# A change to a kernel

A Trainium2 kernel in Tile for eight cores. Each change is traced through the code before it is run; then its result is given, and at the end why.

## The inputs

From the reference program:

~~~python
D_MODEL = 1024
BATCH = 1
SEQ = 256
DEPTH = 2
GLA_HEADS = 4
GLA_DK = 128
GLA_DV = 128
GLA_LOWRANK = 16
GLA_GATE_NORM = 16.0
GLA_CHUNK = 64
MOBA_HEADS = 8
MOBA_HD = 64
MOBA_BLOCK = 256
MOBA_TOPK = 3
MOBA_QCHUNK = 64
ROPE_THETA = 10000.0
MLSTM_HEADS = 4
MLSTM_DQK = 64
MLSTM_DV = 128
MLSTM_CHUNK = 64
MLSTM_CONV = 4
D_FF = 4 * D_MODEL
N_BRANCH = 3
EPS = 1e-6
GLA_K = GLA_HEADS * GLA_DK
GLA_V = GLA_HEADS * GLA_DV
MOBA_W = MOBA_HEADS * MOBA_HD
MLSTM_QK = MLSTM_HEADS * MLSTM_DQK
MLSTM_V = MLSTM_HEADS * MLSTM_DV
IN_SPLITS = (GLA_K, GLA_K, GLA_V, GLA_V, GLA_LOWRANK,
             MOBA_W, MOBA_W, MOBA_W,
             MLSTM_QK, MLSTM_QK, MLSTM_V, MLSTM_V, MLSTM_HEADS, MLSTM_HEADS,
             N_BRANCH * D_MODEL)
D_IN = sum(IN_SPLITS)
kernel_name = "hybrid_gla_moba_mlstm_block"
_drawn_inputs = setup_float32
def setup_float32(seed: int = 0) -> dict:
    key = jax.random.key(0)
    ks = jax.random.split(key, 24)
    def nrm(k, shape, fan_in):
        return jax.random.normal(k, shape, jnp.float32) * (fan_in ** -0.5)
    def gain(k, shape):
        return 1.0 + 0.02 * jax.random.normal(k, shape, jnp.float32)
    f_bias = (jnp.linspace(3.0, 6.0, MLSTM_HEADS, dtype=jnp.float32)[None, :]
              + 0.1 * jax.random.normal(ks[10], (DEPTH, MLSTM_HEADS), jnp.float32))
    return {
        "x": jax.random.normal(ks[0], (BATCH, SEQ, D_MODEL), jnp.float32),
        "norm1_g": gain(ks[1], (DEPTH, D_MODEL)),
        "w_in": nrm(ks[2], (DEPTH, D_MODEL, D_IN), D_MODEL),
        "gla_a_up": nrm(ks[3], (DEPTH, GLA_LOWRANK, GLA_K), GLA_LOWRANK),
        "gla_a_b": 0.02 * jax.random.normal(ks[4], (DEPTH, GLA_K), jnp.float32),
        "gla_norm_g": gain(ks[5], (DEPTH, GLA_DV)),
        "moba_qn_g": gain(ks[6], (DEPTH, MOBA_HD)),
        "moba_kn_g": gain(ks[7], (DEPTH, MOBA_HD)),
        "mlstm_conv_w": nrm(ks[8], (DEPTH, MLSTM_CONV, 2 * MLSTM_QK), MLSTM_CONV),
        "mlstm_i_b": 0.1 * jax.random.normal(ks[9], (DEPTH, MLSTM_HEADS), jnp.float32),
        "mlstm_f_b": f_bias,
        "mlstm_norm_g": gain(ks[11], (DEPTH, MLSTM_DV)),
        "gate_b": 0.02 * jax.random.normal(ks[12], (DEPTH, N_BRANCH * D_MODEL), jnp.float32),
        "w_br_gla": nrm(ks[13], (DEPTH, GLA_V, D_MODEL), GLA_V),
        "w_br_moba": nrm(ks[14], (DEPTH, MOBA_W, D_MODEL), MOBA_W),
        "w_br_mlstm": nrm(ks[15], (DEPTH, MLSTM_V, D_MODEL), MLSTM_V),
        "w_out": nrm(ks[16], (DEPTH, D_MODEL, D_MODEL), D_MODEL),
        "norm2_g": gain(ks[17], (DEPTH, D_MODEL)),
        "w_ff1": nrm(ks[18], (DEPTH, D_MODEL, D_FF), D_MODEL),
        "w_ff2": nrm(ks[19], (DEPTH, D_FF, D_MODEL), D_FF),
    }
def setup_float32(seed=0):
    import zlib
    import numpy as np
    out = dict(_drawn_inputs(seed))
    spreads = {}
    factors = {'gla_a_b': 8.0,
     'gla_norm_g': 6.367,
     'moba_qn_g': 8.0,
     'moba_kn_g': 8.0,
     'mlstm_i_b': 8.0,
     'mlstm_norm_g': 7.184,
     'gate_b': 8.0}
    for name, (base, spread) in spreads.items():
        noise = np.random.default_rng([zlib.crc32(name.encode()), seed]).standard_normal(out[name].shape)
        drawn = base * np.exp(spread * noise) if base else spread * noise
        out[name] = __import__('jax').numpy.asarray(drawn.astype(out[name].dtype))
    for name, factor in factors.items():
        out[name] = (out[name] * factor).astype(out[name].dtype)
    return out
def setup_inputs():
    return {k: jnp.asarray(v).astype(jnp.bfloat16) for k, v in setup_float32(0).items()}
~~~

## The kernel

This version passes the check below. Parts that the changes do not touch are left out, as marked.

~~~python
import math
import numpy as np
import ml_dtypes
from concourse import bass, mybir
BF = mybir.dt.bfloat16
F32 = mybir.dt.float32
F32R = mybir.dt.float32r
AF = mybir.ActivationFunctionType
OP = mybir.AluOpType
AX = mybir.AxisListType
GR = [list(range(8))]
C8 = ("core_a", "core_b", "hbm")
# ... lines 13 to 24 left out
def _core_constants():
    cst = np.zeros((8, 128, 20), np.float32)
    t1 = np.zeros((8, 24, 129), np.float32)
    for c in range(8):
# ... lines 29 to 34 left out
        rows = np.zeros(128)
# ... lines 36 to 76 left out
def kernel(tc, ins, outs):
# ... lines 78 to 96 left out
    ):
        def ps(name, dt=F32):
            return pp.tile([128, 512 if dt == F32 else 1024], dt, tag="bank", name=name)
        def wt(shape, dt, name):
            return wp.tile(shape, dt, name=name)
        def at(shape, dt, name):
            return ap.tile(shape, dt, name=name)
        W = [dict() for _ in range(2)]
        w_in = ins["w_in"]
        def win(l, c0, n):
            return w_in[l][:, bass.ds(c0, n)].rearrange("(k p) n -> p k n", p=128)
        for l in range(2):
            w = W[l]
            w["low"] = wt([128, 8, 24], BF, f"wlow{l}")
            w["aup"] = wt([16, 128], BF, f"aup{l}")
            w["tok"] = wt([128, 8, 322], BF, f"wtok{l}")
            w["vg"] = wt([128, 8, 256], BF, f"wvg{l}")
# ... lines 114 to 116 left out
            w["bg"] = wt([128, 4, 128], BF, f"wbg{l}")
            w["bl"] = wt([128, 4, 128], BF, f"wbl{l}")
            w["bm"] = wt([128, 4, 128], BF, f"wbm{l}")
# ... lines 120 to 131 stand in the diff
            out = []
            if part == 0:
                out.append(eng.dma_start(out=w["tok"][:, :, 0:64], in_=win(l, pid * 64 + 2064, 64)))
                out.append(eng.dma_start(out=w["tok"][:, :, 64:128], in_=win(l, pid * 64 + 2576, 64)))
                out.append(eng.dma_start(out=w["tok"][:, :, 128:192], in_=win(l, pid * 64 + 3088, 64)))
            if part == 1:
                out.append(eng.dma_start(out=w["k"][:], in_=win(l, offk, 128)))
                out.append(eng.dma_start(out=w["q"][:], in_=win(l, offq, 128)))
            if part == 2:
                out.append(eng.dma_start(out=w["vg"][:, :, 0:128], in_=win(l, offv, 128)))
                out.append(eng.dma_start(out=w["vg"][:, :, 128:256], in_=win(l, offg, 128)))
            return out
        def load_gate(l, eng):
            w = W[l]
            return [eng.dma_start(out=w["gate"][:, :, br, :], in_=win(l, own + 5144 + br * 1024, 128)) for br in (0, 2, 1)]
        def load_mid(l, eng):
            w = W[l]
            return [
                eng.dma_start(out=w["bg"][:], in_=ins["w_br_gla"][l].rearrange("(k p) n -> p k n", p=128)),
                eng.dma_start(out=w["bl"][:], in_=ins["w_br_mlstm"][l].rearrange("(k p) n -> p k n", p=128)),
# ... lines 152 to 164 stand in the diff
        sy = nc.sync
        xtok = wt([128, 2, 1024], BF, "xtok")
        idb = wt([128, 128], BF, "idb")
# ... lines 168 to 177 stand in the diff
        half2 = (pid // 2) % 2
        offq = (1 - isM) * h4 * 128 + isM * (half2 * 128 + 3600)
        offk = (1 - isM) * (h4 * 128 + 512) + isM * (half2 * 128 + 3856)
        offv = h4 * 128 + isM * 3088 + 1024
        offg = h4 * 128 + isM * 3088 + 1536
        own = pid * 128
        g.dma_start(out=W[0]["aup"][:], in_=ins["gla_a_up"][0][:, bass.ds(h4 * 128, 128)])
        cst = wt([128, 152], F32, "cst")
        g.dma_start(out=cst[:], in_=d_cst[bass.ds(pid, 1), :, :].rearrange("a p f -> (a p) f"))
        t1 = cst[0:24, 20:149]
        sel = wt([6, 6, 128], BF, "sel")
        sy.dma_start(out=sel[:], in_=d_sel[:, :, :])
        load_front(0, sy, 0)
        rope = wt([128, 2, 3, 32], F32, "rope")
        sy.dma_start(out=rope[:].rearrange("p a b c -> p (a b c)"), in_=d_rope[:, :])
        rowa = wt([4, 128], BF, "rowa")
        v.memset(rowa[:], 0.0)
# ... lines 195 to 207 stand in the diff
        sy.dma_start(out=W[0]["q"][:], in_=win(0, offq, 128))
        load_front(0, sy, 2)
        cr = wt([13, 128], BF, "cr")
        def load_cr():
            g.dma_start(out=cr[0:2, :], in_=ins["norm2_g"][:, bass.ds(own, 128)])
            g.dma_start(out=cr[2:8, :], in_=ins["gate_b"].rearrange("l (br n) -> (l br) n", br=3)[:, bass.ds(own, 128)])
            g.dma_start(out=cr[8:10, :], in_=ins["gla_norm_g"][:, :])
            g.dma_start(out=cr[10:12, :], in_=ins["mlstm_norm_g"][:, :])
            g.dma_start(out=cr[12:13, :], in_=ins["norm1_g"][1:2, bass.ds(own, 128)])
        xown = wt([128, 2, 128], BF, "xown")
# ... lines 218 to 223 stand in the diff
        onesb = wt([128, 128], BF, "onesb")
        v.memset(onesb[:], 1.0)
# ... lines 226 to 229 left out
        rqk = wt([128, 2, 4, 64], F32R, "rqk")
        v.memset(rqk[:].bitcast(F32), 0.0)
        mhalf = wt([128, 4], F32, "mhalf")
        v.memset(mhalf[:], -0.5)
        qs = wt([128, 260], BF, "qs")
        ks = wt([128, 260], BF, "ks")
        v.memset(qs[:], 0.0)
# ... lines 237 to 243 left out
        wbank = pwm.tile([128, 256], F32, name="wbank")
        def warm(n):
# ... lines 246 to 262 stand in the diff
                for k in range(4):
                    pe.transpose(pt[0:24, k * 128:(k + 1) * 128], w["low"][:, z * 4 + k, :], idb[:])
                if z:
# ... lines 266 to 272 stand in the diff
                n = min(3, 8 - k0)
                pw = ps(f"pw{l}{k0}")
                for k in range(k0, k0 + n):
                    pe.matmul(pw[:, (k - k0) * 129:(k - k0 + 1) * 129], lhsT=lt[:, k * 128:(k + 1) * 128], rhs=gd[:], start=True, stop=True)
                dst = w["tok"][:, k0:k0 + n, 192:321]
                src = pw[:, 0:n * 129].rearrange("p (k e) -> p k e", e=129)
                if k0 == 3:
                    s.copy(dst, src)
                else:
                    v.tensor_copy(dst, src)
        xT = at([128, 2, 8, 128], BF, "xT")
# ... lines 284 to 289 stand in the diff
        rh = at([128, 2], F32, "rh")
        rg = at([128, 2], F32, "rg")
        erm = at([128, 2], F32, "erm")
        def rowscale():
            v.tensor_scalar(out=rm[:], in0=st[:], scalar1=1.0 / 1024, scalar2=EPS, op0=OP.mult, op1=OP.add)
            rpow = g.tensor_tensor(out=r[:], in0=rm[:], in1=mhalf[:, 0:2], op=OP.pow)
# ... lines 296 to 303 stand in the diff
                for b in range(2):
                    pe.transpose(pt[:, k * 256 + b * 128:k * 256 + b * 128 + 128], xtok[:, b, (hh * 2 + k) * 128:(hh * 2 + k + 1) * 128], idb[:])
            for k in range(2):
                kk = hh * 2 + k
                src = pt[:, k * 256:(k + 1) * 256].rearrange("p (b f) -> p b f", b=2)
                if k % 2:
# ... lines 310 to 315 stand in the diff
        v.tensor_copy(idf[:], idb[:])
        rows = {}
        def rows_a():
            bca = wt([128, 4, 128], F32, "bca")
            p = ps("pbca")
            for k in range(4):
                pe.matmul(p[:, k * 128:(k + 1) * 128], lhsT=sel[0:4, k, :], rhs=rowa[:], start=True, stop=True)
            s.copy(bca[:], p[:].rearrange("p (k f) -> p k f", k=4))
            rows["a"] = bca
        def rows_b():
            bcb = wt([128, 2, 128], F32, "bcb")
            p = ps("pbcb")
            for k in range(2):
                pe.matmul(p[:, k * 128:(k + 1) * 128], lhsT=sel[0:2, k, :], rhs=rowb[:], start=True, stop=True)
            s.activation(bcb[:, :, 0:64], p[:, 0:256].rearrange("p (k f) -> p k f", k=2)[:, :, 0:64], AF.Copy, scale=0.125)
            s.copy(bcb[:, :, 64:128], p[:, 0:256].rearrange("p (k f) -> p k f", k=2)[:, :, 64:128])
            rows["b"] = bcb
        def rows_conv():
            p = ps("pcb", BF)
            pe.transpose(p[:, 0:16], cb[:], idb[0:16, 0:16])
            c = wt([128, 16], F32, "colc")
            v.tensor_copy(c[:], p[:, 0:16])
            rows["conv"] = c
        def rows_r():
# ... lines 340 to 346 stand in the diff
            d, bca = cv[l], rows["a"]
            fi = wt([128, 1], F32, f"fi{l}")
            sc8 = wt([128, 8], F32, f"sc8{l}")
            yb = wt([128, 129], F32, f"yb{l}")
            v.tensor_tensor(out=sc8[:], in0=bca[:, 2 + l, 0:8], in1=cst[:, 9:17], op=OP.mult)
            v.tensor_reduce(out=yb[:, 128:129], in_=sc8[:, 0:4], axis=AX.X, op=OP.add)
            v.tensor_reduce(out=fi[:], in_=sc8[:, 4:8], axis=AX.X, op=OP.add)
            v.tensor_scalar(out=yb[:, 0:128], in0=bca[:, l, :], scalar1=cst[:, 17:18], scalar2=fi[:], op0=OP.mult, op1=OP.add)
            d["yb"] = yb
        def setup_conv(l, eng):
            d, col = cv[l], rows["conv"]
            cw = wt([128, 8], F32, f"cw{l}")
            eng.tensor_scalar(out=cw[:, 0:4], in0=col[:, l * 4:l * 4 + 4], scalar1=cst[:, 5:6], scalar2=None, op0=OP.mult)
            eng.tensor_scalar(out=cw[:, 4:8], in0=col[:, 8 + l * 4:12 + l * 4], scalar1=cst[:, 7:8], scalar2=None, op0=OP.mult)
            eng.tensor_tensor(out=cw[:, 3:4], in0=cw[:, 3:4], in1=cst[:, 6:7], op=OP.add)
            eng.tensor_tensor(out=cw[:, 7:8], in0=cw[:, 7:8], in1=cst[:, 8:9], op=OP.add)
            dg = wt([128, 8, 128], BF, f"dg{l}")
            d["dg"] = dg
            def build(ts, e):
                for t in ts:
                    if e is s:
                        s.activation(dg[:, t, :], idb[:], AF.Copy, scale=cw[:, t:t + 1])
                        continue
                    e.tensor_scalar(out=dg[:, t, :], in0=idb[:], scalar1=cw[:, t:t + 1], scalar2=None, op0=OP.mult)
            d["build"] = build
        def setup_rope(l):
            d = cv[l]
            TC = wt([128, 2, 2, 64], F32, f"TC{l}")
            TS = wt([128, 2, 2, 64], F32, f"TS{l}")
            gq = rows["b"][:, l, :].rearrange("p (w e) -> p w e", w=2)
            e = v if l == 0 else g
            e.tensor_tensor(
                out=TC[:].rearrange("p b w (h f) -> p b (w h) f", h=2),
                in0=rope[:, :, 0:1, :].to_broadcast([128, 2, 4, 32]),
                in1=rows["b"][:, l:l + 1, :].rearrange("p o (w f) -> p o w f", f=32).to_broadcast([128, 2, 4, 32]),
                op=OP.mult)
            for b in range(2):
                for h in range(2):
# ... lines 385 to 403 stand in the diff
        xres = at([128, 256], F32, "xres")
        def open_cc(outs_, sems, stream):
            cm = tc.collective(replica_groups=GR, shared_outs=outs_, sems=sems, stream=stream)
            return cm, cm.__enter__()
        def send(cc, z, dst, src, pattern="R p f -> S p R f", a2a=False, **kw):
            kw["rearrange" if a2a else "repeat"] = pattern
            return cc.remote_dma_broadcast_einops(dst, src, remote_sem=cc.sems[z], **kw)
        for l in range(2):
            w = W[l]
# ... lines 413 to 415 left out
            def row_mm(colt, name):
                p = ps(f"prb{name}{l}")
                for b in range(2):
                    pe.matmul(p[:, b * 128:(b + 1) * 128], lhsT=colt[:, b:b + 1].to_broadcast([128, 128]), rhs=idf[:], start=True, stop=True)
                o = at([128, 256], F32, f"row{name}")
                return o, p
            def proj(p, o, wk, k0=0, k1=8):
                for k in range(k0, k1):
                    pe.matmul(p[:, o:o + 256], lhsT=wk(k), rhs=xT[:, :, k, :], start=(k == 0), stop=(k == 7))
            rf = r[:].bitcast(F32)
            y = at([128, 2, 129], F32, "y")
            qkv = at([128, 2, 3, 64], F32, "qkv")
            mv = at([128, 2, 64], BF, "mv")
            sp = at([128, 2, 128], BF, "sp")
            sq = at([128, 64], F32, "sq")
            ss = at([128, 2, 2], F32, "ss")
            rn = at([128, 2, 2], F32, "rn")
            ro1 = at([128, 2, 2, 64], F32, "ro1")
            ro2 = at([128, 2, 2, 64], F32, "ro2")
            rk = at([128, 2, 64], F32, "rk")
            pQ = []
            pG = None
            if l == 0:
                rows_a()
# ... lines 440 to 445 stand in the diff
                    pe.matmul(p[:, 0:192], lhsT=xT[:, b, k, :], rhs=w["tok"][:, k, 0:192], start=(k == 0), stop=(k == 7))
                pQ.append(p)
# ... lines 448 to 455 stand in the diff
                        rows_conv()
# ... lines 457 to 496 stand in the diff
            pe.matmul(pM[:, 257:258], lhsT=tri[:, 0, :], rhs=sp[:, 1, 0:1], start=False, stop=True)
            pB = ps(f"pB{l}")
            pe.matmul(pB[:, 0:128], lhsT=sp[:, 0, :], rhs=tri[:, 1, :], start=True, stop=True)
# ... lines 500 to 531 stand in the diff
            s.activation(ek[:], pB[:, 0:256], AF.Exp, scale=cst[:, 1:2])
# ... lines 533 to 547 stand in the diff
                s.activation(D[:, b * 256:b * 256 + 128], DM[:, b, :], AF.Exp, scale=-1.0, bias=u[:, b:b + 1])
            qd = at([128, 256], BF, "qd")
            kd = at([128, 256], BF, "kd")
            qx = at([128, 128], BF, "qx")
# ... lines 552 to 572 stand in the diff
            pe.matmul(pS[:, 128:256], lhsT=kd[:, 0:128], rhs=qx[:], start=True, stop=True)
            pmc = ps(f"pmc{l}")
            for b in range(2):
                pe.matmul(pmc[:, b:b + 1], lhsT=M[0:1, b * 128:(b + 1) * 128], rhs=onesf[0:1, 0:1], start=True, stop=True)
            pvproj(1)
# ... lines 578 to 637 left out
            pOm = ps(f"pOm{l}")
            pe.matmul(pOm[0:64, 0:128], lhsT=mv[:, 0, :], rhs=PT[:, 0:128], start=True, stop=True)
            pe.matmul(pOm[0:64, 128:256], lhsT=mv[:, 0, :], rhs=PT[:, 128:256], start=True, stop=False)
            pe.matmul(pOm[0:64, 128:256], lhsT=mv[:, 1, :], rhs=PT[:, 256:384], start=False, stop=True)
            s.copy(yM[:], pOm[0:64, 0:256])
            incm = send(ccY, 2, yMall[:], yM[:], "R (p k) f -> S (R p) k f", sizes={"k": 4})
# ... lines 644 to 646 left out
            for b in range(2):
                p = ps(f"pY{l}{b}", BF)
# ... lines 649 to 657 stand in the diff
                ccY.wait_inc(ccY.sems[b], inc, acquire=[yall[:, b]])
            cmY.__exit__(None, None, None)
# ... lines 660 to 664 left out
            if l == 0:
                po = ps("pown", BF)
                for b in range(2):
                    pe.transpose(po[:, b * 128:(b + 1) * 128], xown[:, b, :], idb[:])
# ... lines 669 to 675 left out
            for b in range(2):
                sl = slice(b * 128, (b + 1) * 128)
# ... lines 678 to 682 left out
            for b in range(2):
                p = ps(f"pgl{l}{b}")
# ... lines 685 to 687 left out
                pgl.append(p)
            mt2 = at([128, 256], F32, "mt2")
            for b in range(2):
                sl = slice(b * 128, (b + 1) * 128)
                v.scalar_tensor_tensor(out=mix[:, sl], in0=tg[:, 1, sl], scalar=1.0, in1=pbm[b][:, 0:128], op0=OP.add, op1=OP.mult)
            for b in range(2):
                sl = slice(b * 128, (b + 1) * 128)
                v.scalar_tensor_tensor(out=mt[:, sl], in0=tg[:, 0, sl], scalar=1.0, in1=pgl[b][:, 0:128], op0=OP.add, op1=OP.mult)
                v.scalar_tensor_tensor(out=mt2[:, sl], in0=tg[:, 2, sl], scalar=1.0, in1=pgl[b][:, 128:256], op0=OP.add, op1=OP.mult)
# ... lines 697 to 702 stand in the diff
            cmX.__exit__(None, None, None)
# ... lines 704 to 711 stand in the diff
            px = []
            for b in range(2):
                sl = slice(b * 128, (b + 1) * 128)
                p = ps(f"px{l}{b}")
                for k in range(8):
                    pe.matmul(p[:, 0:128], lhsT=w["out"][:, k, :], rhs=mixall[:, b, k, :], start=(k == 0), stop=(k == 7))
                px.append(p)
                evx = v.scalar_tensor_tensor(out=xg[:, sl], in0=p[:, 0:128], scalar=d["g2h"][:], in1=xrg[:, sl], op0=OP.mult, op1=OP.add)
                inc = send(ccZ, b, xall[:, b], xg[:, sl])
            warm(6)
            for b in range(2):
# ... lines 723 to 731 stand in the diff
                    pe.matmul(p[:, b:b + 1], lhsT=sqt[:, b * 128:(b + 1) * 128], rhs=onesb[:, 0:1], start=True, stop=True)
                so = at([128, 2], F32, f"so{name}")
                ev = v.tensor_copy(so[:], p[:, 0:2])
                return so, ev
            def stat_sum(sa, name):
                t = at([128, 2], F32, f"stt{name}")
                v.tensor_reduce(out=t[:], in_=sa[:].rearrange("p r c -> p c r"), axis=AX.X, op=OP.add)
# ... lines 739 to 747 stand in the diff
            cmZ.__exit__(None, None, None)
            rec = at([128, 2, 8, 128], BF, "rec")
            cmF, ccF = open_cc([rec[:, 0], rec[:, 1]], 2, "f")
            hT = at([128, 2, 4, 128], BF, "hT")
            rl = at([128, 2, 4, 128], F32, "rl")
# ... lines 753 to 761 stand in the diff
            for b in range(2):
                for z in range(2):
                    p = ps(f"pu{l}{b}{z}")
                    for m in (2 * z, 2 * z + 1):
                        for k in range(8):
                            pe.matmul(p[:, (m % 2) * 128:(m % 2) * 128 + 128], lhsT=w["f1"][:, k, m * 128:(m + 1) * 128], rhs=xall[:, b, k, :], start=(k == 0), stop=(k == 7))
                    s.activation(rl[:, b, 2 * z:2 * z + 2, :], p[:, 0:256].rearrange("p (m f) -> p m f", m=2), AF.Relu)
                    v.tensor_tensor(out=hT[:, b, 2 * z:2 * z + 2, :], in0=rl[:, b, 2 * z:2 * z + 2, :], in1=rl[:, b, 2 * z:2 * z + 2, :], op=OP.mult)
                if b == 0:
                    st2 = stat_sum(sab, "b")
                    v.tensor_scalar(out=rrm[:], in0=st2[:], scalar1=1.0 / 1024, scalar2=EPS, op0=OP.mult, op1=OP.add)
# ... lines 773 to 775 left out
            def ff2(b, z):
                p = ps(f"pf{l}{b}{z}")
                for m in (2 * z, 2 * z + 1):
                    for k in range(4):
                        pe.matmul(p[:, (m % 2) * 128:(m % 2) * 128 + 128], lhsT=w["f2"][:, k, m * 128:(m + 1) * 128], rhs=hT[:, b, k, :], start=(k == 0), stop=(k == 3))
                dst = part[:, b, 2 * z:2 * z + 2, :]
                src = p[:, 0:256].rearrange("p (m f) -> p m f", m=2)
                return s.copy(dst, src) if z % 2 else v.tensor_copy(dst, src)
            for z in range(4):
                evp = ff2(0, z)
            inc = send(ccF, 0, rec[:, 0], part[:, 0], "R p S f -> S p R f", True)
            if l == 0:
# ... lines 788 to 793 stand in the diff
                fold_b(1, *folded)
                rrrow, prr = row_mm(rr, "rr")
                s.copy(rrrow[:], prr[:, 0:256])
            for b in range(2):
                ccF.wait_inc(ccF.sems[b], inc, acquire=[rec[:, b]])
            cmF.__exit__(None, None, None)
            x3 = at([128, 256], F32, f"x3{l}")
            if l == 0:
                xTn = at([128, 2, 8, 128], BF, "xTn")
# ... lines 803 to 825 stand in the diff
                def pend1(ccT=ccT, saa=saa, sqa=sqa, stat_cols=stat_cols):
                    so, ev = stat_cols(sqa, "a")
                    incs = send(ccT, 2, saa[:], so[:])
                    after(load_front(1, sy, 2), ev)
                    return incs
                def pend2(incs, ccT=ccT, cmT=cmT, saa=saa, stat_sum=stat_sum):
                    ccT.wait_inc(ccT.sems[2], incs, acquire=[saa[:]])
                    cmT.__exit__(None, None, None)
                    return stat_sum(saa, "a")
                xT = xTn
                xres = x3
            else:
# ... lines 838 to 846 left out
                for b in range(2):
# ... lines 848 to 851 left out
                    inc = send(ccO, b, oall[:, b], xz[:, b, :])
                for b in range(2):
                    ccO.wait_inc(ccO.sems[b], inc, acquire=[oall[:, b]])
# ... lines 855 to 857 left out
~~~

## The check

Each version is built for the chip and then run in the instruction-level simulator with its race detector on. The run must end, and the outputs must be finite and agree with the reference within bounds. A version can fail by a data race, a semaphore race, a deadlock, NaN or inf, wrong values, a read of memory that it has not written, or a refusal by the build. The simulator fills memory that was never written with NaN and refuses most reads of bytes that still belong to an earlier tile. Tile gives a tile its slot at its first write; tiles of one tag take their slots in the order in which the code first writes them, while other ready work may be reordered; a deadlock over slots is found when the kernel is built.

## Change 1, to the kernel above

~~~diff
--- before.py
+++ after.py
@@ -120,12 +120,11 @@
             w["out"] = wt([128, 8, 128], BF, f"wout{l}")
             w["f1"] = wt([128, 8, 512], BF, f"wf1{l}")
             w["f2"] = wt([128, 4, 1024], BF, f"wf2{l}")
-        def load_small(l, eng, eng2):
+        def load_small(l, eng):
             w = W[l]
             return [
                 eng.dma_start(out=w["low"][:, :, 0:16], in_=win(l, 2048, 16)),
                 eng.dma_start(out=w["low"][:, :, 16:24], in_=win(l, 5136, 8)),
-                eng2.dma_start(out=w["aup"][:], in_=ins["gla_a_up"][l][:, bass.ds(h4 * 128, 128)]),
             ]
         def load_front(l, eng, part):
             w = W[l]
@@ -152,13 +151,12 @@
                 eng.dma_start(out=w["bm"][:], in_=ins["w_br_moba"][l].rearrange("(p k) n -> p k n", p=128)),
                 eng.dma_start(out=w["out"][:], in_=ins["w_out"][l].rearrange("(p k) n -> p k n", p=128)),
             ]
-        def load_ff(l, eng, z):
-            w = W[l]
-            if z < 2:
-                h = slice(z * 4, z * 4 + 4)
-                return [eng.dma_start(out=w["f1"][:, h], in_=ins["w_ff1"][l].rearrange("(k p) n -> p k n", p=128)[:, h])]
-            c = slice((z - 2) * 512, (z - 1) * 512)
-            return [eng.dma_start(out=w["f2"][:, :, c], in_=ins["w_ff2"][l].rearrange("(k p) n -> p k n", p=128)[:, :, c])]
+        def load_f1(l, eng, zs):
+            src = ins["w_ff1"][l].rearrange("(k p) n -> p k n", p=128)
+            return [eng.dma_start(out=W[l]["f1"][:, 2 * z:2 * z + 2], in_=src[:, 2 * z:2 * z + 2]) for z in zs]
+        def load_f2(l, eng):
+            src = ins["w_ff2"][l].rearrange("(k p) n -> p k n", p=128)
+            return [eng.dma_start(out=W[l]["f2"][:, :, c * 512:c * 512 + 512], in_=src[:, :, c * 512:c * 512 + 512]) for c in range(2)]
         def after(dmas, event):
             for dma in dmas:
                 tc.add_manual_dep(dma.ins, event.ins.name, SYNC, reason="paced prefetch")
@@ -168,10 +166,10 @@
         ca = wt([16, 128], BF, "ca")
         sy.dma_start(out=xtok[:, 0, :], in_=x[0][0:128, :])
         s.dma_start(out=idb[:], in_=d_idb[:, :])
-        s.dma_start(out=xtok[:, 1, :], in_=x[0][128:256, :])
-        sy.dma_start(out=W[0]["low"][:, :, 0:16], in_=win(0, 2048, 16))
+        sy.dma_start(out=xtok[:, 1, :], in_=x[0][128:256, :])
+        s.dma_start(out=ca[:], in_=ins["norm1_g"].rearrange("l (k p) -> (l k) p", p=128))
+        s.dma_start(out=W[0]["low"][:, :, 0:16], in_=win(0, 2048, 16))
         s.dma_start(out=W[0]["low"][:, :, 16:24], in_=win(0, 5136, 8))
-        s.dma_start(out=ca[:], in_=ins["norm1_g"].rearrange("l (k p) -> (l k) p", p=128))
         pid = nc.partition_id()
         isM = pid // 4
         h4 = pid % 4
@@ -195,13 +193,13 @@
         g.dma_start(out=rowa[0:2, :], in_=ins["gla_a_b"][:, bass.ds(h4 * 128, 128)])
         g.dma_start(out=rowa[2:4, 0:4], in_=ins["mlstm_i_b"][:, :])
         g.dma_start(out=rowa[2:4, 4:8], in_=ins["mlstm_f_b"][:, :])
-        rowb = wt([2, 128], BF, "rowb")
-        g.dma_start(out=rowb[0:2, 0:64], in_=ins["moba_qn_g"][:, :])
-        g.dma_start(out=rowb[0:2, 64:128], in_=ins["moba_kn_g"][:, :])
         cb = wt([16, 128], BF, "cb")
         conv = ins["mlstm_conv_w"].rearrange("l t c -> (l t) c")
         g.dma_start(out=cb[0:8, :], in_=conv[:, bass.ds(half2 * 128, 128)])
         g.dma_start(out=cb[8:16, :], in_=conv[:, bass.ds(half2 * 128 + 256, 128)])
+        rowb = wt([2, 128], BF, "rowb")
+        g.dma_start(out=rowb[0:2, 0:64], in_=ins["moba_qn_g"][:, :])
+        g.dma_start(out=rowb[0:2, 64:128], in_=ins["moba_kn_g"][:, :])
         pk = wt([128, 6, 128], BF, "pk")
         sy.dma_start(out=W[0]["k"][:], in_=win(0, offk, 128))
         sy.dma_start(out=pk[:], in_=d_pk[:, :, :])
@@ -218,6 +216,7 @@
         load_gate(0, sy)
         load_mid(0, sy)
         sy.dma_start(out=xown[:], in_=x[0][:, bass.ds(own, 128)].rearrange("(b p) d -> p b d", p=128))
+        sy.dma_start(out=W[1]["aup"][:], in_=ins["gla_a_up"][1][:, bass.ds(h4 * 128, 128)])
         tri = pk
         up = pk[:, 4, :]
         low = pk[:, 5, :]
@@ -246,17 +245,15 @@
             for _ in range(n):
                 pe.matmul(wbank[:], lhsT=onesb[:], rhs=zer[:], start=True, stop=True)
         table(AF.Softplus)
-        warm(14)
-        pca = ps("pca", BF)
-        pe.transpose(pca[:, 0:16], ca[:], idb[0:16, 0:16])
+        warm(8)
         g1c = wt([128, 16], F32, "g1c")
-        v.tensor_copy(g1c[:], pca[:, 0:16])
         idf = wt([128, 128], F32R, "idf")
+        gds = [wt([24, 129], BF, f"gd{l}") for l in range(2)]
+        def make_gd(l):
+            v.tensor_copy(gds[l][:], t1)
+            v.scalar_tensor_tensor(out=gds[l][0:16, 0:128], in0=W[l]["aup"][:], scalar=cst[0:16, 17:18], in1=t1[0:16, 0:128], op0=OP.mult, op1=OP.add)
         def fold_a(l):
             w = W[l]
-            gd = wt([24, 129], BF, f"gd{l}")
-            v.tensor_copy(gd[:], t1)
-            v.scalar_tensor_tensor(out=gd[0:16, 0:128], in0=w["aup"][:], scalar=cst[0:16, 17:18], in1=t1[0:16, 0:128], op0=OP.mult, op1=OP.add)
             lt = wt([24, 1024], BF, f"lt{l}")
             for z in range(2):
                 pt = ps(f"plow{l}{z}", BF)
@@ -266,7 +263,7 @@
                     s.copy(lt[:, z * 512:z * 512 + 512], pt[0:24, 0:512])
                 else:
                     v.tensor_copy(lt[:, 0:512], pt[0:24, 0:512])
-            return lt, gd
+            return lt, gds[l]
         def fold_b(l, lt, gd):
             w = W[l]
             for k0 in (0, 3, 6):
@@ -284,6 +281,9 @@
         st = at([128, 2], F32, "st")
         sqd = at([128, 2, 1024], BF, "sqd")
         s.activation(sqd[:, 0, :], xtok[:, 0, :], AF.Square, accum_out=st[:, 0:1])
+        pca = ps("pca", BF)
+        pe.transpose(pca[:, 0:16], ca[:], idb[0:16, 0:16])
+        s.copy(g1c[:], pca[:, 0:16])
         v.scalar_tensor_tensor(out=sqd[:, 1, :], in0=xtok[:, 1, :], scalar=1.0, in1=xtok[:, 1, :], op0=OP.mult, op1=OP.mult, accum_out=st[:, 1:2])
         rm = at([128, 2], F32, "rm")
         r = at([128, 2], F32R, "r")
@@ -296,8 +296,8 @@
             g.tensor_scalar(out=rh[:], in0=r[:].bitcast(F32), scalar1=0.5, scalar2=None, op0=OP.mult)
             g.tensor_scalar(out=rg[:], in0=r[:].bitcast(F32), scalar1=cst[:, 3:4], scalar2=None, op0=OP.mult)
             return rpow
+        load_cr()
         rowscale()
-        load_cr()
         for hh in range(4):
             pt = ps(f"pxt{hh}", BF)
             for k in range(2):
@@ -310,6 +310,7 @@
                     s.activation(xT[:, :, kk, :], src, AF.Copy, scale=g1c[:, kk:kk + 1])
                 else:
                     v.tensor_scalar(out=xT[:, :, kk, :], in0=src, scalar1=g1c[:, kk:kk + 1], scalar2=None, op0=OP.mult)
+        make_gd(0)
         lt0 = fold_a(0)
         warm(4)
         fold_b(0, *lt0)
@@ -340,7 +341,7 @@
             p = ps("pcr", BF)
             pe.transpose(p[:, 0:13], cr[:], idb[0:13, 0:13])
             c = wt([128, 13], F32, "colr")
-            v.tensor_copy(c[:], p[:, 0:13])
+            s.copy(c[:], p[:, 0:13])
             rows["r"] = c
         cv = [dict(), dict()]
         def setup_gate(l):
@@ -385,19 +386,19 @@
                     hs = slice(h * 32, h * 32 + 32)
                     e.tensor_tensor(out=TS[:, b, :, hs], in0=rope[:, b, 1 + h:2 + h, :].to_broadcast([128, 2, 32]), in1=gq[:, :, 32 - h * 32:64 - h * 32], op=OP.mult)
             d["TC"], d["TS"] = TC, TS
-        def setup_rest(l):
+        def setup_rest(l, e):
             d, col = cv[l], rows["r"]
             hb = wt([128, 3], F32, f"hb{l}")
-            v.tensor_scalar(out=hb[:], in0=col[:, 2 + 3 * l:5 + 3 * l], scalar1=0.5, scalar2=None, op0=OP.mult)
+            e.tensor_scalar(out=hb[:], in0=col[:, 2 + 3 * l:5 + 3 * l], scalar1=0.5, scalar2=None, op0=OP.mult)
             d["hb"] = hb
             g2h = wt([128, 1], F32, f"g2h{l}")
-            v.tensor_scalar(out=g2h[:], in0=col[:, l:1 + l], scalar1=0.5, scalar2=None, op0=OP.mult)
+            e.tensor_scalar(out=g2h[:], in0=col[:, l:1 + l], scalar1=0.5, scalar2=None, op0=OP.mult)
             d["g2h"] = g2h
             d["g2"] = col[:, l:1 + l]
             gn = wt([128, 2], F32, f"gn{l}")
-            v.tensor_scalar(out=gn[:, 0:1], in0=col[:, 8 + l:9 + l], scalar1=cst[:, 3:4], scalar2=0.5, op0=OP.mult, op1=OP.mult)
-            v.tensor_scalar(out=gn[:, 1:2], in0=col[:, 10 + l:11 + l], scalar1=cst[:, 4:5], scalar2=0.5, op0=OP.mult, op1=OP.mult)
-            v.tensor_tensor(out=gn[:, 0:1], in0=gn[:, 0:1], in1=gn[:, 1:2], op=OP.add)
+            e.tensor_scalar(out=gn[:, 0:1], in0=col[:, 8 + l:9 + l], scalar1=cst[:, 3:4], scalar2=0.5, op0=OP.mult, op1=OP.mult)
+            e.tensor_scalar(out=gn[:, 1:2], in0=col[:, 10 + l:11 + l], scalar1=cst[:, 4:5], scalar2=0.5, op0=OP.mult, op1=OP.mult)
+            e.tensor_tensor(out=gn[:, 0:1], in0=gn[:, 0:1], in1=gn[:, 1:2], op=OP.add)
             d["gn"] = gn[:, 0:1]
         for b in range(2):
             v.tensor_copy(va[:, b, 128:129], cst[:, 4:5])
@@ -440,6 +441,8 @@
                 rows_b()
                 setup_gate(0)
                 setup_rope(0)
+            else:
+                incs = pend1()
             for b in range(2):
                 p = ps(f"pQ{l}{b}")
                 for k in range(8):
@@ -448,8 +451,6 @@
                 s.copy(qkv[:, b].rearrange("p w e -> p (w e)"), p[:, 0:192])
                 for c in range(2):
                     s.activation(sq[:], p[:, c * 64:c * 64 + 64], AF.Square, scale=0.125, accum_out=ss[:, b, c:c + 1])
-                if l == 1 and b == 0:
-                    incs = pend1()
                 if b == 0:
                     pG = ps(f"pG{l}")
                     if l == 0:
@@ -457,40 +458,37 @@
                 for k in range(8):
                     pe.matmul(pG[:, b * 129:b * 129 + 129], lhsT=xT[:, b, k, :], rhs=w["tok"][:, k, 192:321], start=(k == 0), stop=(k == 7))
             TC, TS = d["TC"], d["TS"]
-            def rotate(b):
-                v.tensor_tensor(out=ro2[:, b, :, 0:32], in0=qkv[:, b, 0:2, 32:64], in1=TS[:, b, :, 0:32], op=OP.mult)
-                v.tensor_tensor(out=ro2[:, b, :, 32:64], in0=qkv[:, b, 0:2, 0:32], in1=TS[:, b, :, 32:64], op=OP.mult)
-                v.tensor_tensor(out=ro1[:, b], in0=qkv[:, b, 0:2, :], in1=TC[:, b], op=OP.mult)
-                v.tensor_tensor(out=rqk[:, b, 0, :], in0=ro1[:, b, 0, :], in1=ro2[:, b, 0, :], op=OP.add)
-                v.tensor_tensor(out=rk[:, b, :], in0=ro1[:, b, 1, :], in1=ro2[:, b, 1, :], op=OP.add)
-            rotate(0)
-            if l == 0:
-                setup_conv(0, v)
-                d["build"](range(4, 8), v)
+            def rotate(b, e):
+                e.tensor_tensor(out=ro2[:, b, :, 0:32], in0=qkv[:, b, 0:2, 32:64], in1=TS[:, b, :, 0:32], op=OP.mult)
+                e.tensor_tensor(out=ro2[:, b, :, 32:64], in0=qkv[:, b, 0:2, 0:32], in1=TS[:, b, :, 32:64], op=OP.mult)
+                e.tensor_tensor(out=ro1[:, b], in0=qkv[:, b, 0:2, :], in1=TC[:, b], op=OP.mult)
+                e.tensor_tensor(out=rqk[:, b, 0, :], in0=ro1[:, b, 0, :], in1=ro2[:, b, 0, :], op=OP.add)
+                e.tensor_tensor(out=rk[:, b, :], in0=ro1[:, b, 1, :], in1=ro2[:, b, 1, :], op=OP.add)
             if l == 1:
+                rotate(0, v)
                 st = pend2(incs)
                 rpow = rowscale()
-                after(load_gate(1, sy) + load_mid(1, sy), rpow)
+                after(load_gate(1, sy) + load_mid(1, sy) + load_f1(1, sy, range(2)), rpow)
+            else:
+                setup_conv(0, g)
+                d["build"](range(4, 8), s)
+                d["build"](range(4), g)
             cmY, ccY = open_cc([yall[:, 0], yall[:, 1], yMall[:]], 3, "y")
             for b in range(2):
                 v.scalar_tensor_tensor(out=y[:, b, :], in0=pG[:, b * 129:b * 129 + 129], scalar=rf[:, b:b + 1], in1=d["yb"][:], op0=OP.mult, op1=OP.add)
                 s.activation(sp[:, b, :], y[:, b, 0:128], AF.Softplus)
             table(AF.Exp)
             if l == 0:
-                d["build"](range(4), s)
+                rotate(0, v)
             v.tensor_scalar(out=erm[:], in0=rm[:], scalar1=EPS, scalar2=None, op0=OP.mult)
-            rotate(1)
-            v.tensor_tensor(out=ss[:], in0=ss[:], in1=erm[:].rearrange("p (b o) -> p b o", o=1).to_broadcast([128, 2, 2]), op=OP.add)
+            rotate(1, v if l == 0 else g)
+            (v if l == 0 else g).tensor_tensor(out=ss[:], in0=ss[:], in1=erm[:].rearrange("p (b o) -> p b o", o=1).to_broadcast([128, 2, 2]), op=OP.add)
             g.tensor_tensor(out=rn[:].rearrange("p b w -> p (b w)"), in0=ss[:].rearrange("p b w -> p (b w)"), in1=mhalf[:], op=OP.pow)
-            for b in range(2):
-                g.tensor_scalar(out=mv[:, b, :], in0=qkv[:, b, 2, :], scalar1=rf[:, b:b + 1], scalar2=None, op0=OP.mult)
+            rrow, prb = row_mm(r, "r")
+            v.tensor_copy(rrow[:], prb[:, 0:256])
             pk_ = ps(f"pk{l}")
             proj(pk_, 0, lambda k: w["k"][:, k, :])
-            rrow, prb = row_mm(r, "r")
-            v.tensor_copy(rrow[:], prb[:, 0:256])
             v.tensor_tensor(out=ks[:, 3:259], in0=pk_[:, 0:256], in1=rrow[:], op=OP.mult)
-            pq_ = ps(f"pq{l}")
-            proj(pq_, 0, lambda k: w["q"][:, k, :], 0, 4)
             pM = ps(f"pM{l}")
             pe.matmul(pM[:, 256:257], lhsT=tri[:, 0, :], rhs=sp[:, 0, 0:1], start=True, stop=True)
             pe.matmul(pM[:, 257:258], lhsT=onesb[:], rhs=sp[:, 0, 0:1], start=True, stop=False)
@@ -500,32 +498,33 @@
             pe.matmul(pB[:, 128:256], lhsT=sp[:, 1, :], rhs=tri[:, 2, :], start=True, stop=True)
             pe.matmul(pB[:, 258:259], lhsT=sp[:, 0, :], rhs=tri[:, 3, 0:1], start=True, stop=False)
             pe.matmul(pB[:, 258:259], lhsT=sp[:, 1, :], rhs=tri[:, 3, 1:2], start=False, stop=True)
-            proj(pq_, 0, lambda k: w["q"][:, k, :], 4, 8)
+            pq_ = ps(f"pq{l}")
+            proj(pq_, 0, lambda k: w["q"][:, k, :])
             u = at([128, 2], F32, "u")
             ur = at([128, 2], F32R, "ur")
             bpc = at([128, 2], F32, "bpc")
             v.tensor_scalar(out=bpc[:], in0=pM[:, 256:258], scalar1=cst[:, 4:5], scalar2=None, op0=OP.mult)
-            for b in range(2):
-                v.tensor_scalar(out=rqk[:, b, 2, :], in0=rk[:, b, :], scalar1=rn[:, b, 1:2], scalar2=None, op0=OP.mult)
             v.tensor_tensor(out=ur[:], in0=bpc[:], in1=y[:, :, 128], op=OP.add)
             v.tensor_tensor(out=u[:], in0=bpc[:], in1=y[:, :, 128], op=OP.add)
-            pT = [ps(f"pTq{l}"), ps(f"pTk{l}")]
-            for i in range(2):
-                for b in range(2):
-                    pe.matmul(pT[i][:, b * 128:b * 128 + 128], lhsT=rqk[:, b, 2 * i:2 * i + 2, :].rearrange("p a e -> p (a e)"), rhs=idf[:], start=True, stop=True)
             for b in range(2):
                 pe.matmul(pM[:, b * 128:(b + 1) * 128], lhsT=ur[:, b:b + 1].to_broadcast([128, 128]), rhs=idf[:], start=True, stop=True)
             v.tensor_tensor(out=qs[:, 3:259], in0=pq_[:, 0:256], in1=rrow[:], op=OP.mult)
-            qkT = at([64, 512], F32R, "qkT")
-            v.tensor_copy(qkT[:, 256:512], pT[1][0:64, 0:256])
             M = at([128, 256], F32, "M")
             v.tensor_tensor_scan(out=M[:], data0=pM[:, 0:256], data1=zer[:], initial=0.0, op0=OP.max, op1=OP.max)
+            for b in range(2):
+                v.tensor_scalar(out=rqk[:, b, 2, :], in0=rk[:, b, :], scalar1=rn[:, b, 1:2], scalar2=None, op0=OP.mult)
             pck = ps(f"pck{l}")
             for t in range(4):
                 pe.matmul(pck[:, 0:256], lhsT=d["dg"][:, 4 + t, :], rhs=ks[:, t:t + 256], start=(t == 0), stop=(t == 3))
+            pT = [ps(f"pTq{l}"), ps(f"pTk{l}")]
             pcq = ps(f"pcq{l}")
-            for t in range(4):
-                pe.matmul(pcq[:, 0:256], lhsT=d["dg"][:, t, :], rhs=qs[:, t:t + 256], start=(t == 0), stop=(t == 3))
+            for i in range(2):
+                for b in range(2):
+                    pe.matmul(pT[i][:, b * 128:b * 128 + 128], lhsT=rqk[:, b, 2 * i:2 * i + 2, :].rearrange("p a e -> p (a e)"), rhs=idf[:], start=True, stop=True)
+                if i == 0:
+                    for t in range(4):
+                        pe.matmul(pcq[:, 0:256], lhsT=d["dg"][:, t, :], rhs=qs[:, t:t + 256], start=(t == 0), stop=(t == 3))
+            qkT = at([64, 512], F32R, "qkT")
             ek = at([128, 256], F32, "ek")
             eq = at([128, 256], F32, "eq")
             ecc = at([128, 1], F32, "ecc")
@@ -533,15 +532,28 @@
             s.activation(eq[:], pB[:, 0:256], AF.Exp, scale=cst[:, 0:1], bias=cst[:, 2:3])
             s.activation(ecc[:], pB[:, 258:259], AF.Exp, scale=cst[:, 0:1])
             s.copy(qkT[:, 0:256], pT[0][0:64, 0:256])
+            pV = [ps(f"pV{l}{b}") for b in range(2)]
+            def pvproj(b, k0=0, k1=8):
+                for k in range(k0, k1):
+                    pe.matmul(pV[b][:, 0:256], lhsT=xT[:, b, k, :], rhs=w["vg"][:, k, :], start=(k == 0), stop=(k == 7))
+            if l == 1:
+                pvproj(0, 0, 4)
             pA2 = ps(f"pA2{l}")
             pe.matmul(pA2[:, 0:128], lhsT=idb[:], rhs=low, start=True, stop=False)
             pe.matmul(pA2[:, 0:128], lhsT=qkT[:, 0:128], rhs=qkT[:, 256:384], start=False, stop=True)
             pe.matmul(pA2[:, 128:256], lhsT=qkT[:, 128:256], rhs=qkT[:, 256:384], start=True, stop=True)
             pe.matmul(pA2[:, 256:384], lhsT=idb[:], rhs=low, start=True, stop=False)
             pe.matmul(pA2[:, 256:384], lhsT=qkT[:, 128:256], rhs=qkT[:, 384:512], start=False, stop=True)
+            if l == 0:
+                rows_r()
+            pvproj(0, 4 * l)
             DM = at([128, 2, 128], F32, "DM")
             for b in range(2):
                 g.tensor_tensor(out=DM[:, b, :], in0=M[:, b * 128:(b + 1) * 128], in1=up, op=OP.add)
+            for b in range(2):
+                g.tensor_scalar(out=mv[:, b, :], in0=qkv[:, b, 2, :], scalar1=rf[:, b:b + 1], scalar2=None, op0=OP.mult)
+            if l == 0:
+                setup_rest(0, g)
             D = at([128, 384], F32, "D")
             s.activation(D[:, 128:256], M[:, 128:256], AF.Exp, scale=-1.0, bias=u[:, 0:1])
             for b in range(2):
@@ -552,21 +564,12 @@
             nm = at([128, 2], F32, "nm")
             nmr = at([128, 2], F32, "nmr")
             v.tensor_tensor(out=kd[:], in0=pck[:, 0:256], in1=ek[:], op=OP.mult)
+            v.tensor_copy(qkT[:, 256:512], pT[1][0:64, 0:256])
             v.tensor_tensor(out=qd[:], in0=pcq[:, 0:256], in1=eq[:], op=OP.mult)
             v.tensor_scalar(out=qx[:], in0=qd[:, 128:256], scalar1=ecc[:], scalar2=None, op0=OP.mult)
             v.tensor_reduce(out=nm[:, 0:1], in_=pA2[:, 0:128], axis=AX.X, op=OP.max, negate=True)
             v.tensor_reduce(out=nm[:, 1:2], in_=pA2[:, 128:384], axis=AX.X, op=OP.max, negate=True)
             v.tensor_tensor(out=nmr[:], in0=nm[:], in1=rn[:, :, 0], op=OP.mult)
-            pV = []
-            def pvproj(b):
-                p = ps(f"pV{l}{b}")
-                for k in range(8):
-                    pe.matmul(p[:, 0:256], lhsT=xT[:, b, k, :], rhs=w["vg"][:, k, :], start=(k == 0), stop=(k == 7))
-                pV.append(p)
-            if l == 0:
-                rows_r()
-                setup_rest(0)
-            pvproj(0)
             pS = ps(f"pS{l}")
             pe.matmul(pS[:, 0:128], lhsT=kd[:, 0:128], rhs=qd[:, 0:128], start=True, stop=True)
             pe.matmul(pS[:, 256:384], lhsT=kd[:, 128:256], rhs=qd[:, 128:256], start=True, stop=True)
@@ -649,9 +652,7 @@
                 pe.transpose(p[:, 0:128], yt[:, b, :], idb[:])
                 evy = v.tensor_scalar(out=yT[:, b * 128:(b + 1) * 128], in0=p[:, 0:128], scalar1=d["gn"], scalar2=None, op0=OP.mult)
                 inc = send(ccY, b, yall[:, b], yT[:, b * 128:(b + 1) * 128])
-            if l == 0:
-                after(load_small(1, sy, sy), evy)
-            after(load_ff(l, sy, 0) + load_ff(l, sy, 1), evy)
+            after(load_f1(l, sy, range(3) if l == 0 else range(2, 4)), evy)
             pg2 = gproj(2)
             ccY.wait_inc(ccY.sems[2], incm, acquire=[yMall[:]])
             for b in range(2):
@@ -697,6 +698,8 @@
                 v.tensor_tensor(out=mt[:, sl], in0=mt[:, sl], in1=mix[:, sl], op=OP.add)
                 evm = v.tensor_tensor(out=mixb[:, sl], in0=mt[:, sl], in1=mt2[:, sl], op=OP.add)
                 inc = send(ccX, b, mixall[:, b], mixb[:, sl], "R (p k) f -> S (R p) k f", sizes={"k": 8})
+            if l == 0:
+                after(load_f1(0, sy, range(3, 4)), evm)
             warm(10)
             for b in range(2):
                 ccX.wait_inc(ccX.sems[b], inc, acquire=[mixall[:, b]])
@@ -704,8 +707,6 @@
             xall = at([128, 2, 8, 128], BF, "xall")
             sab = at([128, 8, 2], F32, f"sab{l}")
             cmZ, ccZ = open_cc([xall[:, 0], xall[:, 1], sab[:]], 3, "z")
-            if l == 0:
-                folded = fold_a(1)
             xg = at([128, 256], BF, "xg")
             x2 = at([128, 256], F32, "x2")
             sqb = at([128, 256], BF, "sqb")
@@ -723,9 +724,6 @@
                 sl = slice(b * 128, (b + 1) * 128)
                 v.scalar_tensor_tensor(out=x2[:, sl], in0=px[b][:, 0:128], scalar=0.5, in1=xres[:, sl], op0=OP.mult, op1=OP.add)
                 s.activation(sqb[:, sl], x2[:, sl], AF.Square)
-            if l == 0:
-                x2g = at([128, 256], F32, "x2g")
-                s.activation(x2g[:], x2[:], AF.Copy, scale=rows["r"][:, 12:13])
             def stat_cols(sqt, name):
                 p = ps(f"pst{name}{l}")
                 for b in range(2):
@@ -739,9 +737,9 @@
                 return t
             so, evs = stat_cols(sqb, "b")
             incs = send(ccZ, 2, sab[:], so[:])
-            after(load_ff(l, sy, 2) + load_ff(l, sy, 3), evs)
-            if l == 0:
-                after(load_front(1, sy, 0), evs)
+            after(load_f2(l, sy), evs)
+            if l == 0:
+                after(load_small(1, sy) + load_front(1, sy, 0), evs)
             for b in range(2):
                 ccZ.wait_inc(ccZ.sems[b], inc, acquire=[xall[:, b]])
             ccZ.wait_inc(ccZ.sems[2], incs, acquire=[sab[:]])
@@ -753,9 +751,10 @@
             rr = at([128, 2], F32R, "rr")
             rrm = at([128, 2], F32, "rrm")
             if l == 0:
+                make_gd(1)
                 setup_rope(1)
                 setup_gate(1)
-                setup_rest(1)
+                setup_rest(1, v)
                 setup_conv(1, v)
                 cv[1]["build"](range(4), g)
                 cv[1]["build"](range(4, 8), v)
@@ -788,6 +787,8 @@
                 after([sy.dma_start(out=W[1]["k"][:], in_=win(1, offk, 128))], evp)
             for z in range(4):
                 evp = ff2(1, z)
+                if l == 0 and z == 1:
+                    folded = fold_a(1)
             send(ccF, 1, rec[:, 1], part[:, 1], "R p S f -> S p R f", True)
             if l == 0:
                 after([sy.dma_start(out=W[1]["q"][:], in_=win(1, offq, 128))], evp)
@@ -803,23 +804,18 @@
                 saa = at([128, 8, 2], F32, "saa")
                 cmT, ccT = open_cc([xTn[:, 0], xTn[:, 1], saa[:]], 3, "t")
                 xg3 = at([128, 256], BF, "xg3")
-                rrg = at([128, 256], F32, "rrg")
                 sqa = at([128, 256], BF, "sqa")
-                s.activation(rrg[:], rrrow[:], AF.Copy, scale=rows["r"][:, 12:13])
                 table(AF.Softplus)
-                pr = []
                 for b in range(2):
                     sl = slice(b * 128, (b + 1) * 128)
                     p = ps(f"pr{l}{b}")
                     for k in range(8):
                         pe.matmul(p[:, 0:128], lhsT=idb[:], rhs=rec[:, b, k, :], start=(k == 0), stop=(k == 7))
-                    pr.append(p)
                     warm(3 if b == 0 else 9)
-                    v.tensor_tensor(out=x3[:, sl], in0=p[:, 0:128], in1=rrg[:, sl], op=OP.mult)
-                    evt = v.tensor_tensor(out=xg3[:, sl], in0=x3[:, sl], in1=x2g[:, sl], op=OP.add)
-                    inc = send(ccT, b, xTn[:, b], xg3[:, sl])
                     v.tensor_tensor(out=x3[:, sl], in0=p[:, 0:128], in1=rrrow[:, sl], op=OP.mult)
                     v.tensor_tensor(out=x3[:, sl], in0=x3[:, sl], in1=x2[:, sl], op=OP.add)
+                    v.tensor_scalar(out=xg3[:, sl], in0=x3[:, sl], scalar1=rows["r"][:, 12:13], scalar2=None, op0=OP.mult)
+                    inc = send(ccT, b, xTn[:, b], xg3[:, sl])
                     s.activation(sqa[:, sl], x3[:, sl], AF.Square)
                 for b in range(2):
                     ccT.wait_inc(ccT.sems[b], inc, acquire=[xTn[:, b]])
~~~

### Trace

1. Hunks in order.
- `load_small` loses the `aup` DMA. `load_ff` becomes `load_f1` (quarters of `f1`) and `load_f2` (halves of `f2`).
- Startup DMAs of `xtok`, `ca`, `low`, `rowb`, `cb` change queue or order. `W[1]["aup"]` gets its own `sy` DMA.
- The `pca` transpose moves after the Square, its copy goes to `s`, and `gd` becomes `gds` with `make_gd`.
- `load_cr` precedes `rowscale`. The `colr` copy moves to `s`. `setup_rest` takes an engine.
- `pend1` moves ahead of `pQ`. `rotate` takes an engine, and `setup_conv(0)` and its builds go to `g` and `s`.
- `mv`, `rows_r`, `setup_rest(0)` and the tag "bank" tiles `prb`, `pk`, `pq`, `pT`, `pcq`, `pV`, `pA2` are re-ordered.
- `f1` prefetches are re-paced. `fold_a(1)` moves into `ff2(1, z)`.
- `x2g`, `rrg`, `pr`, `evt` go away, and `xg3` is now computed from `x3`.

2. Is every weight byte still loaded? For `f1`, `2 * z:2 * z + 2` with z = 0..3 covers k = 0..7. Layer 0 issues `range(3)` after `evy` and `range(3, 4)` after `evm`. Layer 1 issues `range(2)` after `rpow` and `range(2, 4)` after `evy`. Each quarter appears once and precedes `pu` in the code. `load_f2` covers columns 0:512 and 512:1024 after `evs`, before `ff2`. Layers have separate tiles through `f"wf1{l}"`.

3. `low` and `aup`. `W[0]["low"]` gets columns 0:16 and 16:24 from two `s` DMAs. `W[0]["aup"]` keeps its `g` DMA. `W[1]["aup"]` is loaded at the `sy` line after `load_mid(0, sy)`, where `h4` is already defined. `W[1]["low"]` comes from `load_small(1, sy)` after `evs`, and its reader `fold_a(1)` now runs after `ff2(1, 1)`, later in the code. The dependency is tracked per tile.

4. `gds`. `make_gd(0)` stands before `fold_a(0)`, and `make_gd(1)` stands in the `if l == 0` setup block before `fold_a(1)`. Each copies `t1`, shape [24, 129], then overwrites rows 0:16, columns 0:128, from `aup` [16, 128]. `fold_a` returns `gds[l]`, so `fold_b(1, *folded)` has written data. `folded` is bound at z == 1 of the `ff2(1, z)` loop, before `fold_b`.

5. `g1c`. Its first readers are the `xT` scalings in the `hh` loop. `s.copy(g1c[:], pca[:, 0:16])` precedes that loop. ScalarE may read bf16 from PSUM.

6. GpSimd and PSUM: is any operand handed to `g` in PSUM? The Trainium skill's PSUM page says GpSimd cannot touch it.
- `setup_conv(0, g)` reads `rows["conv"]`, which is `colc` in SBUF, plus `cst` and `idb`.
- `setup_rest(0, g)` reads `colr`, copied out by `s.copy(c[:], p[:, 0:13])`.
- `rotate(1, g)` reads `qkv`, `TS`, `TC`, `ro1`, `ro2`, all from `at` or `wt`.
- The `ss` addition reads `ss` and `erm`.
None is PSUM. The F32R output of `rotate` on `g` is the same kind as the `pow` that writes `r`, a tile declared F32R.

7. `setup_rest` ordering. For l = 0, `rows_r()` stands right after `pA2`, before `setup_rest(0, g)`. `d["gn"]`, `hb` and `g2h` are read in later stages. For l = 1, `setup_rest(1, v)` reads the same `rows["r"]`.

8. `pend1` early. It needs `sqa`, written before the `ccT.wait_inc` pair on sems 0 and 1. It sends on `sems[2]` once, and `pend2(incs)` waits on `sems[2]` once, before `cmT.__exit__` and before `open_cc(..., "y")`. Could the new position hold back the peer's wait? The `psta1` matmul now precedes the `pQ` matmuls, so every core sends sooner. `incs` is set in the `else` of the same iteration that uses it. No semaphore has changed owner.

9. Could the later `mv` read a wrong `r`? In layer 0 `rf` views `r`, and the next write of `r` is layer 1's `rowscale`. In layer 1 `rowscale` precedes `mv`. Its consumer, `pOm`, comes after both. Likewise `ss` for b = 0 and 1 is written by the `s.activation(sq...)` calls before the addition, and `rn` follows it.

10. `rqk`. Slot 0 comes from `rotate(0)` and `rotate(1)`, slot 2 from the `rn` scaling, now after the scan. The `pT` matmuls follow both. Slots 1 and 3 are zero from the memset. In layer 0 `rotate(0, v)` still precedes these. `qkT[:, 0:256]` comes from `pT[0]` through `s`, `qkT[:, 256:512]` from `pT[1]` through `v`. The `v` copy is written in the code after the `pA2` matmuls. Is that a read before a write? The printed `pA2` matmul lines `rhs=qkT[:, 256:384]` precede `v.tensor_copy(qkT[:, 256:512], pT[1][0:64, 0:256])` in the code.11. Follow it. In the code after the change the order is: `qkT = at([64, 512], F32R, "qkT")`, then `s.copy(qkT[:, 0:256], pT[0][0:64, 0:256])`, then the five `pA2` matmuls, then `DM`, `mv`, `D`, `kd`, and only then the `v.tensor_copy`. The old copy, just after `qkT` was created, is among the removed lines. No other printed line writes columns 256:512, and the span from the new `qkT` line to the `pA2` matmuls is printed without a gap.

12. Could Tile reorder the copy ahead? Dependencies are taken as the instructions are traced. A read traced before a write makes the write wait for the read. So the three matmuls with `rhs=qkT[:, 256:384]` and `rhs=qkT[:, 384:512]` depend only on the `s.copy`, and the copy from `pT[1]` is held until they finish. Since that pair is ordered, it is not a race. No cycle arises either: `kd` needs `pck` and `ek`, and neither needs `pA2`.

13. What is in those bytes? In layer 0, on every core, columns 256:512 of this tile have had no write. The slot was taken by the `s.copy` on columns 0:256. The matmuls therefore read bytes that the kernel never wrote, filled with NaN, or bytes that an earlier tile left. The scores in `pA2` then reach `nm` through the max reduces, and `nmr`. The later copy supplies the keys too late.

14. Remaining places. `pV[0]` in layer 1 is opened with k = 0..3 and closed with k = 4..7 in its own bank, so no other `start` clears its bits. At `pA2` the older live banks `pM` and `pB` are released by the scan and by `ek`, `eq`, `ecc`, none of which needs `pA2`. The bank count is left out, but no slot cycle shows in the printed lines. `xg3 = (p*rrrow + x2)*g` equals the former expression, and `x3` is written before each use. Removed names `evt`, `pr`, `rrg`, `x2g` have no printed reader.

15. Weighing: one fault, certain on every schedule, in the first layer: the `pA2` matmuls read `qkT[:, 256:512]` before its only writer. NaN downstream would be a consequence of that read, and wrong values would follow only if the bytes were finite. The forecast is a failure by a read of unwritten memory.

Verdict before the run: it reads memory that it has not written, or goes out of bounds (chance of passing: 4 in 100).

### Result

The version read memory that it had not written, or went out of bounds.

~~~text
concourse.bass_interp.WorkerFailure: Worker process crashed during simulation: 1 (exit code 1), 2 (exit code 1), 3 (exit code 1), 4 (exit code 1), 5 (exit code 1), 6 (exit code 1), 7 (exit code 1), 8 (exit code 1)
Worker 1 raised RuntimeError: Attempt to read data for sbuf tensor qkT_488 (id: 95) accessed memory that's uninitialized
(The other workers' errors are in this exception's `raised`, and on stderr.)
~~~

## Trying a fix

Steps 10 to 13 found this fault: Worker 1's uninitialized sbuf tensor qkT_488 (id: 95) is `qkT`, whose columns 256:512 the `pA2` matmuls read. The repair must supply those keys first, so the moved copy from `pT[1]` returns ahead of `pA2`, beside the copy from `pT[0]`.

~~~diff
--- before.py
+++ after.py
@@ -533,4 +533,5 @@
             s.activation(ecc[:], pB[:, 258:259], AF.Exp, scale=cst[:, 0:1])
             s.copy(qkT[:, 0:256], pT[0][0:64, 0:256])
+            v.tensor_copy(qkT[:, 256:512], pT[1][0:64, 0:256])
             pV = [ps(f"pV{l}{b}") for b in range(2)]
             def pvproj(b, k0=0, k1=8):
@@ -565,5 +566,4 @@
             nmr = at([128, 2], F32, "nmr")
             v.tensor_tensor(out=kd[:], in0=pck[:, 0:256], in1=ek[:], op=OP.mult)
-            v.tensor_copy(qkT[:, 256:512], pT[1][0:64, 0:256])
             v.tensor_tensor(out=qd[:], in0=pcq[:, 0:256], in1=eq[:], op=OP.mult)
             v.tensor_scalar(out=qx[:], in0=qd[:, 128:256], scalar1=ecc[:], scalar2=None, op0=OP.mult)
~~~

Both halves of `qkT` are now written before `pA2`, so its matmuls wait for both copies. The copy needs only the `pT[1]` matmuls, traced above it, and frees their bank without waiting for `pA2`. No tile is added and no bank's first write moves. What remains is a second fault in the large reorder, in prefetches, collectives or left-out lines, that the stop in layer 0 hid; none shows in print. Chance of passing: 88 in 100.

The patched version passed the check.

The run confirms that the patch cures the fault for the simulator; the patched version was not run on a chip. All three reads of the key columns now follow their write. It gives up one detail of the change: the key copy no longer stands behind `kd` in VectorE's code. The pass also answers the forecast's worry about a hidden second fault. No other place to mend shows in print.

## Why change 1 failed

The deciding rule comes from the check: a version must not read memory that it has not written. Tile orders accesses as the code issues them, so a write placed behind a read waits for the read. Before the change, the key copy stood directly under the creation of `qkT`, ahead of every `pA2` matmul, and that place alone protected the read.

A chip would be harmed too: by the code's order the matmuls take whatever the bytes hold, so the layer-0 scores are not built from the keys. No run on a chip is shown.

The trace in hindsight. The forecast was right. Steps 10 and 11 decided it by reading the order off the printed span, and step 12 rightly excluded a rescue by reordering.

Step 14's slot doubt rested on a left-out bank count; the failing version reached the simulation, so its own build found no deadlock. The patched version, which keeps the other moves, settles steps 2 to 9 for the simulator.

To carry over. When a change moves a copy that fills one part of a tile, list every reader of that part and check that the copy still stands before the first of them in the code, because Tile turns a later write into a wait on the read.
